# A change to a kernel

A Trainium2 kernel in Tile. Each change is traced through the code before it is run; then its result is given, and at the end why.

## The inputs

From the reference program:

~~~python
D_MODEL = 1024
BATCH = 1
SEQ = 256
DEPTH = 2
CTX_LEN = 256
GRID_W = 64
HEAD_DIM = 64
ATTN_WIDTH = D_MODEL // 2
SGU_WIDTH = D_MODEL // 4
FOURIER_WIDTH = D_MODEL // 4
MIX_WIDTH = ATTN_WIDTH + SGU_WIDTH + FOURIER_WIDTH
N_Q_HEADS = ATTN_WIDTH // HEAD_DIM
N_KV_HEADS = N_Q_HEADS // 4
KV_WIDTH = N_KV_HEADS * HEAD_DIM
SGU_HEAD_DIM = 64
N_SGU_HEADS = SGU_WIDTH // SGU_HEAD_DIM
FOURIER_GROUP_DIM = 64
N_FOURIER_GROUPS = FOURIER_WIDTH // FOURIER_GROUP_DIM
IN_WIDTH = ATTN_WIDTH + 2 * KV_WIDTH + 2 * SGU_WIDTH + FOURIER_WIDTH
Q_END = ATTN_WIDTH
K_END = Q_END + KV_WIDTH
V_END = K_END + KV_WIDTH
U_END = V_END + SGU_WIDTH
G_END = U_END + SGU_WIDTH
WINDOW = 128
BLOCK = 128
CHUNK = 128
D_FF = 4 * D_MODEL
ROPE_THETA = 10000.0
EPS = 1e-6
NEG_INF = -1e30
DEPTH_2 = 1
PLE_DIM = 256
LRU_WIDTH = D_MODEL
LRU_BLOCKS = 8
LRU_BLOCK = LRU_WIDTH // LRU_BLOCKS
CONV_WIDTH = 4
LRU_C = 8.0
LRU_A_MIN = 0.9
LRU_A_MAX = 0.999
GLA_HEADS = 4
GLA_RANK = 16
GLA_TAU = 16.0
def setup_inputs(seed=0):
    out = dict(first_inputs(seed))
    for name, value in second_inputs(seed + 1).items():
        if name != "x":
            out[name + "_2"] = value
    return out
def setup_inputs(seed=0):
    import zlib
    import numpy as np
    out = dict(_drawn_inputs(seed))
    spreads = {}
    factors = {'sink': 8.0,
     'b_sgu': 7.235,
     'g_sgu': 36.945,
     'ln2_g_2': 8.696,
     'ln2_b_2': 8.138,
     'w_ple_gate_2': 23.648,
     'b_ple_gate_2': 200.0,
     'p_2': 5.972,
     'w_ple_2': 5.931}
    for name, (base, spread) in spreads.items():
        noise = np.random.default_rng([zlib.crc32(name.encode()), seed]).standard_normal(out[name].shape)
        drawn = base * np.exp(spread * noise) if base else spread * noise
        out[name] = __import__('jax').numpy.asarray(drawn.astype(out[name].dtype))
    for name, factor in factors.items():
        out[name] = (out[name] * factor).astype(out[name].dtype)
    return out
~~~

## The kernel

This version passes the check below. Parts that the changes do not touch are left out, as marked.

~~~python
import math
from contextlib import ExitStack
import numpy as np
import concourse.bass as bass
import concourse.tile as tile
from concourse import mybir
from concourse._compat import with_exitstack
F32 = mybir.dt.float32
F32R = mybir.dt.float32r
U8 = mybir.dt.uint8
U32 = mybir.dt.uint32
I32 = mybir.dt.int32
AF = mybir.ActivationFunctionType
ALU = mybir.AluOpType
AX = mybir.AxisListType
PSUM = bass.MemoryType.PSUM
P = 128
D = 1024
S = 256
T = 512
KC = 8
NE = 32
CAP = 64
EPS = 1e-6
EPS5 = 1e-5
ALPHA = 2.0 ** 0.25
XS = (256, 512, 1)
CS = (0, 256, 0)
ORDER = ("kv small q a2 t2 a3 t2 a0 t2 a1 t2 t1 u t1 g t2 f dft sx fx sc fc m1x m2x m0x m1c m2c m0c ox oc",
         "small q kv a2 t2 a3 t2 t1 u t1 g t2 f dft sx fx m1x m2x m0x ox")
BIG = 16
LEVELS = (64, 32, 16, 8, 4, 2, 1)
PRM = {}
# ... lines 34 to 41 left out
NPRM = _off
def constants():
# ... lines 44 to 66 left out
    col = np.tile(np.arange(64), 4).astype(f)
# ... lines 68 to 91 left out
    out["iota"] = np.concatenate([np.tile(np.arange(S), (P, 1)), np.arange(P)[:, None]], 1).astype(f)
    return out
def cols(v):
    v = np.asarray(v)
    return v.reshape(-1, P).T
def kmajor(w, n):
    k, m = w.shape
    return np.ascontiguousarray(w.reshape(k // P, P, m // n, n).transpose(2, 1, 0, 3))
def layout(i):
    A = {}
# ... lines 102 to 106 left out
    def put(name, blocks):
        o, n = PRM[name]
        prm[:, o:o + n] = np.concatenate(blocks, 1)
# ... lines 110 to 134 left out
    A["b_sgu"] = i["b_sgu"]
    w2 = i["w_in_2"][0]
    sp = np.cumsum([0, 1024, 1024, 512, 512, 1024, 1024, 16, 1024, 1024])
    seg = [w2[:, sp[n]:sp[n + 1]] for n in range(9)]
    A["w_in2"] = np.concatenate([kmajor(seg[n], 256) for n in (2, 3, 0, 4, 1, 7, 8, 5)])
    A["w_glr"] = np.ascontiguousarray(seg[6].reshape(KC, P, 16).transpose(1, 0, 2))
# ... lines 141 to 156 left out
def bcast(ap, parts):
    return bass.AP(tensor=ap.tensor, offset=ap.offset, ap=[[0, parts]] + list(ap.ap))
class Emit:
    def __init__(self, tc, A, out, cap=CAP):
        self.tc, self.nc, self.A, self.out, self.cap = tc, tc.nc, A, out, cap
        self.flip = 0
    def run(self):
        with ExitStack() as top:
            tc = self.tc
            self.turn = 0
            self.w1 = self.ring(top, "w1", 4, "right")
            self.rings = [self.w1] * 4
            self.cst = top.enter_context(tc.tile_pool(name="cst", bufs=1, side="left"))
            with ExitStack() as sx:
                self.xp = sx.enter_context(tc.tile_pool(name="xp", bufs=1, side="left"))
                self.load_consts()
                with ExitStack() as s1:
                    self.tm = s1.enter_context(tc.tile_pool(name="tm1", bufs=2, side="left"))
                    self.c1 = s1.enter_context(tc.tile_pool(name="c1", bufs=1, side="left"))
                    self.yp = s1.enter_context(tc.tile_pool(name="yp", bufs=3, side="left"))
                    self.wh = s1.enter_context(tc.tile_pool(name="wh1", bufs=3, side="left"))
                    self.ps = s1.enter_context(tc.tile_pool(name="ps1", bufs=2, space=PSUM))
                    self.hp = s1.enter_context(tc.tile_pool(name="hp", bufs=2, side="left"))
                    self.block1()
                self.keep = top.enter_context(tc.tile_pool(name="keep", bufs=1, side="right"))
                self.h1 = self.keep.tile([P, 2, D], F32, name="h1")
                self.io = self.const("iota", [P, S + 1], pool=self.keep)
                self.bu = self.const("b_up", [P, 512], pool=self.keep)
                self.oh0 = self.keep.tile([P, 2, 64], F32, name="oh0")
                s2, s5 = ExitStack(), ExitStack()
                self.late = s2.enter_context(tc.tile_pool(name="late", bufs=1, side="right"))
                self.tm = s2.enter_context(tc.tile_pool(name="tm2", bufs=2, side="right"))
                self.pg = top.enter_context(tc.tile_pool(name="pg", bufs=2, space=PSUM))
                self.ps = s2.enter_context(tc.tile_pool(name="ps2", bufs=3, space=PSUM))
                self.wh = s5.enter_context(tc.tile_pool(name="wh2", bufs=3, side="right"))
                with ExitStack() as s3:
                    self.b2 = s3.enter_context(tc.tile_pool(name="b2", bufs=1, side="left"))
                    self.block2()
            self.w2 = self.ring(top, "w2", 9, "left")
            yp = s5.enter_context(tc.tile_pool(name="y2", bufs=1, side="right"))
            self.y2 = [yp.tile([P, KC, S], F32R, name="y" + e) for e in ("hi", "lo")]
# ... lines 198 to 200 left out
            s5.close()
            self.w3 = self.ring(top, "w3", 5, "left")
            self.tick(5)
            self.block2_end()
# ... lines 205 to 209 left out
    def ring(self, st, name, n, side):
        pool = st.enter_context(self.tc.tile_pool(name=name, bufs=n, side=side))
        return pool
    def const(self, name, shape, dt=F32, pool=None, q=None):
        t = (pool or self.cst).tile(shape, dt, name="c_" + name)
        (q or self.nc.scalar).dma_start(t, self.A[name])
        return t
    def load_consts(self):
        nc, A, cst = self.nc, self.A, self.cst
        self.xT = self.xp.tile([P, KC, T], F32, tag="x", name="xT")
# ... lines 220 to 222 left out
        self.ones = cst.tile([P, P], F32, name="ones")
        nc.vector.memset(self.ones, 1.0)
        self.nhalf = cst.tile([P, 1], F32, name="nhalf")
        nc.vector.memset(self.nhalf, -0.5)
        self.rk = cst.tile([P, 2, NE], F32, name="rk")
        self.G = cst.tile([P, 2, NE], F32, name="G")
        self.GT = cst.tile([NE, S], F32, name="GT")
        self.sp = cst.tile([P, 8], F32, name="sp")
        self.cnt = cst.tile([1, 1], I32, name="cnt")
        self.cum = cst.tile([P, NE], F32, name="cum")
        self.ex = cst.tile([P, NE], F32, name="ex")
        self.num = cst.tile([P, NE], F32, name="num")
        self.perm = cst.tile([P, NE], F32, name="perm")
        self.pi = cst.tile([1, NE], I32, name="pi")
    def block1(self):
        nc, A = self.nc, self.A
        def load(st):
            nc.sync.dma_start(self.xT[:, :, st[0]:st[1]], A["xt"][:, :, st[0]:st[1]])
        def normed(st):
            self.xsum(st)
            R = self.spread(self.rs(self.xs[st[2]], 1.0 / D, EPS))
            x = self.ytile("xn")
            for k in range(KC):
                nc.vector.tensor_mul(x[:, k, :], self.xT[:, k, st[0]:st[1]], R[:, :S])
            return x
# ... lines 248 to 264 left out
    def pr(self, name, n=None, l=0):
        o, w = PRM[name]
        n = n or w
        return self.prm[:, o + l * n:o + l * n + n]
    def mm(self, out, lhsT, rhs, start=True, stop=True):
        self.nc.tensor.matmul(out, lhsT, rhs, start=start, stop=stop)
    def tr(self, out, in_):
        k = in_.shape[0]
        self.nc.tensor.transpose(out, in_, self.ident[:k, :k])
    def add(self, out, a, b):
        self.flip ^= 1
        (self.nc.vector if self.flip else self.nc.gpsimd).tensor_add(out, a, b)
    def bank(self, tag="mm", bufs=None, shape=(P, 512)):
        return self.ps.tile(list(shape), F32, tag=tag, name=tag, bufs=bufs)
    def aux(self):
        return self.bank("aux", 3)
    def gbank(self):
        return self.pg.tile([P, 512], F32, tag="g", name="g")
    def slot(self, pool=None):
        if pool is None:
            pool = self.rings[self.turn % len(self.rings)]
            self.turn += 1
        return pool.tile([P, 2048], F32, tag="raw", name="raw")
    def load(self, src, pool=None):
        raw = self.slot(pool)
        dst = raw
        if len(src.shape) == 3:
            dst = raw.rearrange("p (a b) -> p a b", a=src.shape[1])
        self.nc.sync.dma_start(dst, src)
        return raw
    def weight(self, src, cut):
        raw = self.load(src).rearrange("p (k n) -> p k n", n=src.shape[2])
        k, n = src.shape[1:]
        out = []
        for j in range(2):
            r = raw[:, j * k // 2:(j + 1) * k // 2, :] if cut == 0 else raw[:, :, j * n // 2:(j + 1) * n // 2]
            shape = [P] + list(r.shape[1:])
            hi = self.wh.tile(shape, F32R, tag="whi", name="whi")
            lo = self.wh.tile(shape, F32R, tag="wlo", name="wlo")
# ... lines 304 to 307 left out
    def split(self, f, hi, lo):
        self.nc.scalar.activation(hi, f, AF.Copy)
        self.nc.gpsimd.tensor_sub(lo, f, hi.bitcast(F32))
    def gemm_t(self, out, w, m, h, c0, c1, ks=range(KC), first=True, last=True):
        (wh, wl), (hh, hl) = w, h
        ks = list(ks)
        for i, k in enumerate(ks):
            a, b = wh[:, i, m * P:m * P + P], wl[:, i, m * P:m * P + P]
            self.mm(out, a, hh[:, k, c0:c1], first and i == 0, False)
            self.mm(out, a, hl[:, k, c0:c1], False, False)
            self.mm(out, b, hh[:, k, c0:c1], False, last and i == len(ks) - 1)
    def gemm_2(self, outs, w, h, c0, c1):
        for k in range(KC):
            for p, (wh, wl) in zip(outs, w):
                self.mm(p, wh[:, k, :], h[0][:, k, c0:c1], k == 0, False)
                self.mm(p, wh[:, k, :], h[1][:, k, c0:c1], False, False)
                self.mm(p, wl[:, k, :], h[0][:, k, c0:c1], False, k == KC - 1)
    def gemm_r(self, out, w, h, t0):
        hh, hl = h
        nk = w[0][0].shape[1]
        for j in range(2):
            wh, wl = w[j]
            for i in range(nk):
                k = j * nk + i
                a, b = hh[:, k, t0:t0 + P], hl[:, k, t0:t0 + P]
                self.mm(out, a, wh[:, i, :], k == 0, False)
                self.mm(out, a, wl[:, i, :], False, False)
                self.mm(out, b, wh[:, i, :], False, k == 2 * nk - 1)
    def htiles(self, n=T):
        hi = self.hp.tile([P, KC, n], F32R, tag="H", name="hhi")
        lo = self.hp.tile([P, KC, n], F32R, tag="H", name="hlo")
        return hi, lo
    def ytile(self, name):
        return self.yp.tile([P, KC, S], F32, tag="Y", name=name)
    def cols(self, sums, n=S):
        nt = n // P
        pa = self.aux()
        for q, parts in enumerate(sums):
            for t in range(nt):
                for j, s in enumerate(parts):
                    self.mm(pa[:, q * nt + t:q * nt + t + 1], s[:, t * P:t * P + P], self.ones[:, 0:1], j == 0,
                            j == len(parts) - 1)
        return pa[:, 0:nt * len(sums)]
    def rs(self, src, scale, eps):
        r = self.tm.tile([P, 4], F32, tag="r", name="r", bufs=6)[:, :src.shape[1]]
        self.nc.vector.tensor_scalar(r, src, scale, eps, op0=ALU.mult, op1=ALU.add)
        self.nc.gpsimd.tensor_tensor(r, r, self.nhalf.to_broadcast(list(r.shape)), op=ALU.pow)
        return r
    def rstd(self, parts, n, scale, eps):
        return self.spread(self.rs(self.cols([parts], n), scale, eps))
    def spread(self, r, pb=None):
        if pb is None:
            pb = self.aux()
        for t in range(r.shape[1]):
            self.tr(pb[:, t * P:t * P + P], r[:, t:t + 1].to_broadcast([P, P]))
        return pb
    def square(self, acc, src, n=2):
        nc = self.nc
        k = len(acc)
        if k < n:
            s = self.tm.tile([P, S], F32, tag="acc", name="sacc", bufs=4)
# ... lines 369 to 371 left out
        q = self.tm.tile([P, S], F32, tag="sq", name="sq", bufs=3)
# ... lines 373 to 376 left out
    def xsum(self, st):
        acc = []
        for k in range(KC):
            self.square(acc, self.xT[:, k, st[0]:st[1]])
        self.nc.vector.tensor_copy(self.xs[st[2]], self.cols([acc[:2]]))
    def pre(self, l, n, st, h, R, ks=range(KC)):
# ... lines 383 to 386 left out
        for k in ks:
            t = self.tm.tile([P, S], F32, tag="nf", name="nf")
# ... lines 389 to 393 left out
            if k % 2:
                f = self.tm.tile([P, S], F32, tag="nt", name="f")
# ... lines 396 to 399 left out
    def affine(self, l, n, st, h, x):
        nc = self.nc
        c0, c1, r = st
        g, sh = self.der[l][:, n], self.mod[l][:, 24 * n:24 * n + 8]
        for k in range(KC):
            a, b, hi = g[:, k, r:r + 1], sh[:, k, r:r + 1], h[0][:, k, c0:c1]
            f = self.tm.tile([P, S], F32, tag="nf", name="f")
            nc.scalar.activation(hi, x[:, k, :], AF.Identity, scale=a, bias=b)
            nc.vector.tensor_scalar(f, x[:, k, :], a, b, op0=ALU.mult, op1=ALU.add)
            (nc.gpsimd if k % 2 else nc.vector).tensor_sub(h[1][:, k, c0:c1], f, hi.bitcast(F32))
    def feed(self, sums, l, n, st, k, y, src, more=True):
# ... lines 411 to 414 left out
        if first:
            sums += [self.tm.tile([P, S], F32, tag="acc", name="sum%d" % i, bufs=4) for i in range(3 if more else 1)]
        q = [s if first else self.tm.tile([P, S], F32, tag="sq", name="sq", bufs=3) for s in sums]
# ... lines 418 to 425 left out
    def chain(self, st, y, sums, h=None, nxt=None):
        nc = self.nc
        c0, c1, r = st
        c = self.tm.tile([P, 3, 2], F32, tag="c", name="c")[:, :len(sums)]
# ... lines 430 to 432 left out
        if nxt:
            v = self.tm.tile([P, 2], F32, tag="r", name="v", bufs=6)
# ... lines 435 to 440 left out
        for k in range(KC):
            t = self.tm.tile([P, S], F32, tag="nt", name="nt")
# ... lines 443 to 447 left out
    def ada_setup(self):
        nc, cst = self.nc, self.c1
        sg = cst.tile([P, KC, 2], F32, name="sg")
        nc.scalar.activation(sg, self.cc, AF.Sigmoid)
        self.sil = cst.tile([P, KC, 32], F32, name="sil")
        nc.vector.memset(self.sil, 0.0)
        nc.vector.tensor_mul(self.sil[:, :, 0:2], self.cc, sg)
        self.mod = [cst.tile([P, 48, 2], F32, name="mod%d" % l) for l in range(2)]
        self.xs = [cst.tile([P, 2], F32, name="xs%d" % r) for r in range(2)]
        self.der = [cst.tile([P, 4, KC, 2], F32, name="der%d" % l) for l in range(2)]
    def ada(self, l, *gs):
        nc = self.nc
        for g in gs:
# ... lines 461 to 468 left out
            ev = self.tm.tile([P, T], F32, tag="ev", name="adev", bufs=1)
# ... lines 470 to 481 left out
    def tick(self, n=1):
        for _ in range(n):
            next(self.todo, None)
    def ada_fin(self, l, n):
        nc = self.nc
        name, sec = (("g_pre_mix", 1), ("g_pre_ff", 4), ("g_post_mix", 2), ("g_post_ff", 5))[n]
        gb = self.pr(name, 8, l)[:, :, None].to_broadcast([P, KC, 2])
        nc.vector.scalar_tensor_tensor(self.der[l][:, n], self.mod[l][:, 8 * sec:8 * sec + 8, :],
                                       1.0 if n < 2 else 0.0, gb, op0=ALU.add, op1=ALU.mult)
    def layer(self, l, streams, wkv=None):
        tc, nc, A, h = self.tc, self.nc, self.A, self.h
        with tc.tile_pool(name="mx%d" % l, bufs=1, side="left") as mx:
            m = {}
            for st in streams:
                m[st[2]] = self.ytile("mT")
            self.mixers(l, mx, h, m, wkv, ORDER[l])
        self.ff(l, streams)
    def mixers(self, l, mx, h, m, wkv, order):
# ... lines 500 to 502 left out
        qT = mx.tile([P, 4, T], F32, name="qT")
        kT = mx.tile([P, T], F32, name="kT")
        vt = mx.tile([P, 4, P], F32, name="vt")
        uT = mx.tile([P, 2, T], F32, name="uT")
        gt = mx.tile([P, 4, 256], F32, name="gt")
        ft = mx.tile([P, 4, 256], F32, name="ft")
        sk = mx.tile([P, 8], F32, name="sk")
        am = mx.tile([P, 896], F32, name="am")
        def small():
            nc.sync.dma_start(sk, bcast(A["sink"][l], P))
            nc.sync.dma_start(am, A["amask"])
        tick = self.tick
        def rope(dst):
            pr = self.aux()
            self.mm(pr[:, :256], self.rotT, dst)
            t1 = self.tm.tile([P, S], F32, tag="nt", name="rt")
            t2 = self.tm.tile([P, S], F32, tag="nf", name="rt2")
            nc.gpsimd.tensor_mul(t1, dst, self.rope[:, 0, :])
            nc.vector.tensor_mul(t2, pr[:, :256], self.rope[:, 1, :])
            nc.gpsimd.tensor_add(dst, t1, t2)
        def kv():
            w = wkv or self.weight(A["w_in"][l, 0], 1)
            vT = self.tm.tile([P, T], F32, tag="ev", name="vT", bufs=1)
# ... lines 526 to 550 left out
        def u():
            w = self.weight(A["w_in"][l, 3], 1)
            for j in range(2):
                p = self.bank()[:, :T - c0]
                self.gemm_t(p, w[j], 0, h, c0, T)
                nc.scalar.activation(uT[:, j, c0:T], p, AF.Gelu_apprx_tanh)
        def g():
            w = self.weight(A["w_in"][l, 4], 0)
            for t in range(c0 // P, 4):
                p = self.bank()[:, :256]
                self.gemm_r(p, w, h, t * P)
                nc.scalar.activation(gt[:, t, :], p, AF.Gelu_apprx_tanh)
        def f():
            w = self.weight(A["w_in"][l, 5], 0)
            for t in range(c0 // P, 4):
                p = self.bank()[:, :256]
                self.gemm_r(p, w, h, t * P)
                nc.vector.tensor_copy(ft[:, t, :], p)
        def dft():
            s = self.slot()
            nc.sync.dma_start(s[:, 0:1280], A["dft"])
            nc.sync.dma_start(s[:, 1280:1792].rearrange("p (h q) -> p h q", h=4), A["w_sgu"][l])
            for hd in range(4):
                q = hd % 2
                nc.sync.dma_start(s[64 * q:64 * q + 64, 1792 + P * (hd // 2):1920 + P * (hd // 2)],
                                  bcast(A["b_sgu"][l, hd], 64))
            self.dft = s
        def fourier(st):
            s = self.dft
            self.fourier(st, ft, s[:, 0:1024].rearrange("p (t n) -> p t n", t=2),
                         s[:, 1024:1280].rearrange("p (t n) -> p t n", t=2), m[st[2]])
        def sgu(st):
            s = self.dft
            self.sgu(mx, st, gt, uT, s[:, 1280:1792].rearrange("p (h q) -> p h q", h=4),
                     s[:, 1792:2048].rearrange("p (h q) -> p h q", h=2), self.pr("g_sgu", 2, l), m[st[2]])
        def out(st):
            y, sums = self.ytile("yT"), []
            for c in range(4):
                w = self.weight(A["w_out"][l, c], 1)
                for j in range(2):
                    p = self.bank()[:, :S]
                    self.gemm_t(p, w[j], 0, h, st[0], st[1])
                    self.feed(sums, l, 2, st, 2 * c + j, y, p)
            self.chain(st, y, sums, h, (l, 1))
# ... lines 595 to 607 left out
    def attend(self, mx, t, qT, kT, vt, sk, am, m):
# ... lines 609 to 613 left out
        for g in range(4):
# ... lines 615 to 617 left out
            s = mx.tile([P, 2, 512], F32, tag="s", name="s", bufs=2)
            z = mx.tile([P, 16], F32, tag="z", name="z", bufs=2)
# ... lines 620 to 639 left out
            if g % 2 == 0:
                pT = mx.tile([P, 8, 2, P], F32, tag="pT", name="pT", bufs=2)
# ... lines 642 to 660 left out
    def sgu(self, mx, st, gt, uT, ws, bs, gs, mT):
# ... lines 662 to 664 left out
        z = mx.tile([P, 8], F32, name="gst", tag="gst", bufs=2)
        for t in range(2):
            sq = self.tm.tile([P, 256], F32, tag="nf", name="gsq")
# ... lines 668 to 673 left out
        for hp in range(2):
# ... lines 675 to 679 left out
            tmp = self.tm.tile([P, S], F32, tag="nt", name="st")
# ... lines 681 to 684 left out
    def fourier(self, st, ft, dft_s, dft_c, mT):
        nc = self.nc
        for c in range(2):
            p = self.bank()
            for t in range(2):
                self.mm(p, ft[:, st[0] // P + t, c * P:c * P + P], dft_s[:, t, :], t == 0, t == 1)
            a = self.tm.tile([P, T], F32, tag="ev", name="fa", bufs=1)
            nc.scalar.activation(a, p, AF.Copy)
            p2 = self.bank()[:, :S]
            self.mm(p2, dft_c[:, 0, :], a[:, 0:256], True, False)
            self.mm(p2, dft_c[:, 1, :], a[:, 256:512], False, True)
            nc.vector.tensor_copy(mT[:, 6 + c, :], p2)
    def merge(self, l, mT, st, h, a, b):
        nc = self.nc
        gm = self.pr("g_mix", 8, l)
        c0, c1, _ = st
        acc = []
        for k in range(a, b):
            self.square(acc, mT[:, k, :])
        R = self.rstd(acc[:2], S, 1.0 / ((b - a) * P), EPS)
        for k in range(a, b):
            f = self.tm.tile([P, S], F32, tag="nf", name="nf")
            nc.vector.scalar_tensor_tensor(f, mT[:, k, :], gm[:, k:k + 1], R[:, 0:S], op0=ALU.mult, op1=ALU.mult)
            self.split(f, h[0][:, k, c0:c1], h[1][:, k, c0:c1])
    def ff(self, l, streams):
        tc, nc, A, h = self.tc, self.nc, self.A, self.h
        NG = 8
        both = len(streams) == 2
        lo, hi = (0, T) if both else (256, T)
        with tc.tile_pool(name="ffp%d" % l, bufs=2, side="left") as fp:
            at = {}
            def atile(g):
                if g not in at:
                    at[g] = (fp.tile([P, 4, T], F32R, tag="ah", name="ah"),
                             fp.tile([P, 4, T], F32R, tag="al", name="al"))
                return at[g]
            def up(g, c0, c1):
                ah, al = atile(g)
                n = c1 - c0
                for c in range(2):
# ... lines 725 to 728 left out
                    for j in range(2):
# ... lines 730 to 735 left out
                        r = fp.tile([P, T], F32, tag="rl", name="rl")[:, :n]
                        f = fp.tile([P, T], F32, tag="rf", name="rf")[:, :n]
# ... lines 738 to 786 left out
    def block2(self):
        tc, nc, A, bp = self.tc, self.nc, self.A, self.b2
        sm = self.const("smask", [P, 2, S], pool=bp)
        wg = self.const("w_glr", [P, KC, 16], pool=bp)
        gw = bp.tile([16, 512], F32, tag="E", name="gw")
        nc.scalar.dma_start(gw, A["gla_w"])
        x = self.xT[:, :, 256:512]
        def b4(name, bufs=1):
            return bp.tile([P, 4, S], F32, tag=name, name=name, bufs=bufs)
# ... lines 796 to 803 left out
        for k in range(KC):
            self.mm(pg[:16, :S], wg[:, k, :], x[:, k, :], k == 0, k == KC - 1)
        gl = self.tm.tile([16, S], F32, tag="nt", name="gl")
        nc.scalar.activation(gl, pg[:16, :S], AF.Copy)
# ... lines 808 to 813 left out
        xc = self.xp.tile([P, KC, S], F32, tag="x", name="xc")
        ya = self.ya = self.late.tile([P, KC, S], F32, name="ya")
# ... lines 816 to 830 left out
        lw = bp.tile([P, 2, 8, P], F32, tag="b8", name="lw", bufs=2)
        nc.scalar.dma_start(lw, A["lru_w"])
        cw, cb = self.pr("conv_w"), self.pr("conv_b")
        def conv(m, p):
            xp = bp.tile([P, S + 4], F32, tag="xp", name="xp", bufs=2)
            nc.gpsimd.memset(xp[:, 0:4], 0.0)
            nc.scalar.activation(xp[:, 4:], p, AF.Copy)
            o = xc[:, m, :]
            nc.vector.tensor_scalar(o, xp[:, 1:1 + S], cw[:, m:m + 1], cb[:, m:m + 1], op0=ALU.mult, op1=ALU.add)
            for j in range(1, 4):
                nc.vector.scalar_tensor_tensor(o, xp[:, 1 + j:1 + j + S], cw[:, 8 * j + m:8 * j + m + 1], o,
                                               op0=ALU.mult, op1=ALU.add)
        proj(conv, 4)
        self.lru(b4, lw, xc, ya)
        v = bp.tile([P, 2, D], F32, tag="b8", name="v", bufs=2)
# ... lines 846 to 868 left out
    def block2_gates(self):
        nc, ya, o = self.nc, self.ya, self.o
        def times(y, f):
            def evac(m, p):
                t = self.tm.tile([P, S], F32, tag="nt", name="tt")
                nc.scalar.activation(t, p, f)
                nc.vector.tensor_mul(y[:, m, :], y[:, m, :], t)
            return evac
        def step(evac):
            for c in range(4):
                self.proj(lambda m, p: evac(2 * c + m, p), 1)
                self.tick()
# ... lines 881 to 884 left out
        def silu(m, p):
            t = self.tm.tile([P, S], F32, tag="nt", name="sg")
            nc.scalar.activation(t, p, AF.Sigmoid)
            u = self.tm.tile([P, S], F32, tag="nf", name="su")
            nc.vector.tensor_mul(u, p, t)
            nc.gpsimd.tensor_mul(u, o[:, m, :], u)
            nc.vector.tensor_add(u, ya[:, m, :], u)
            self.split(u, yh[:, m, :], yl[:, m, :])
        step(silu)
        t = self.tm.tile([1, 4], F32, tag="r", name="ex", bufs=6)
        nc.scalar.activation(t[:, 0:1], self.ident[0:1, 0:1], AF.Exp)
    def ahead(self):
        w1, w2, w3, w4 = (lambda: self.w1), (lambda: self.w2), (lambda: self.w3), (lambda: self.w4)
        pools = iter([w2] * 9 + [w1] * 4 + [w3] * 5 + [w4] * 2 + [w2] * 4)
        self.W = {0: ([], []), 1: ([], [])}
        for _ in range(7):
            yield
        for e in range(2):
            for k in range(KC):
                self.W[e][0].append(self.up_chunk(NE - 1 - e, k, next(pools)()))
                yield
            for c in range(4):
                self.W[e][1].append(self.dn_chunk(NE - 1 - e, c, next(pools)()))
                yield
    def hsplit(self, name):
        return tuple(self.late.tile([P, KC, S], F32R, tag="H", name=name + e, bufs=2) for e in ("hi", "lo"))
    def block2_out(self):
        nc, A = self.nc, self.A
        yh, yl = self.y2
        xt = self.h1
        for nh in range(2):
            pt = [self.bank(), self.bank()]
            for kh in range(2):
                w = self.weight(A["w_out2"][kh, nh], 0)
                if nh == 1 and kh == 1:
                    self.tick(4)
                for t in range(2):
                    for j in range(2):
                        for i in range(2):
                            k = 4 * kh + 2 * j + i
                            a, b = yh[:, k, t * P:t * P + P], yl[:, k, t * P:t * P + P]
                            self.mm(pt[t], a, w[j][0][:, i, :], k == 0, False)
                            self.mm(pt[t], a, w[j][1][:, i, :], False, False)
                            self.mm(pt[t], b, w[j][0][:, i, :], False, k == KC - 1)
            for t in range(2):
                d = xt[:, t, 512 * nh:512 * nh + 512]
                nc.vector.scalar_tensor_tensor(d, d, ALPHA, pt[t], op0=ALU.mult, op1=ALU.add)
    def block2_end(self):
        nc, lp, xt = self.nc, self.late, self.h1
        hT = lp.tile([P, KC, S], F32, tag="H", name="h1T", bufs=2)
# ... lines 935 to 937 left out
        g, be = self.pr("ln1_g"), self.pr("ln1_b")
# ... lines 939 to 953 left out
    def norm_tok(self, out, src):
        nc = self.nc
        z = self.tm.tile([P, 16], F32, tag="bn", name="bn", bufs=2)
        for j in range(2):
            nc.vector.bn_stats(z[:, 6 * j:6 * j + 6], src[:, 512 * j:512 * j + 512])
        mv = z[:, 12:14]
        nc.vector.bn_aggr(mv, z[:, 0:12].rearrange("p (a b) -> p a b", b=6))
        r = z[:, 14:15]
        nc.vector.tensor_scalar(r, mv[:, 1:2], EPS5, None, op0=ALU.add)
        nc.gpsimd.tensor_tensor(r, r, self.nhalf, op=ALU.pow)
        nc.vector.tensor_scalar(out, src, mv[:, 0:1], r, op0=ALU.subtract, op1=ALU.mult)
    def gla(self, b4, q, k, b64, b128, v):
        nc, bp = self.nc, self.b2
        gf = bp.tile([P, len(LEVELS), P], F32, tag="K", name="gf", bufs=4)
        nc.scalar.dma_start(gf, self.A["gmask"])
        gm = bp.tile([P, len(LEVELS), P], U8, name="gm")
        nc.gpsimd.tensor_copy(gm, gf)
        S0 = [bp.tile([P, 4, P], F32, name="S%d" % t) for t in range(2)]
        S1 = bp.tile([P, 4, P], F32, name="S10")
        def scores(out, a, b, tj, ti):
            for hd in range(4):
                self.mm(out[:, hd * P:hd * P + P], a[:, hd, tj * P:tj * P + P], b[:, hd, ti * P:ti * P + P])
# ... lines 976 to 981 left out
        QK = [(b4("K", 4), b4("K", 4)) for _ in range(2)]
        for n, L in enumerate((128,) + LEVELS):
# ... lines 984 to 997 left out
            Q, K = QK[n % 2]
# ... lines 999 to 1015 left out
        o = self.o = self.late.tile([P, KC, S], F32, name="o")
# ... lines 1017 to 1029 left out
        for hp in range(2):
            R = self.rstd([acc[:, 2 * hp:2 * hp + 2, :].rearrange("p a b -> p (a b)")], 512, 1.0 / 256, EPS5)
# ... lines 1032 to 1062 left out
    def decay(self):
        nc = self.nc
        lam = self.pr("lam")
        z = self.tm.tile([P, 64], F32, tag="ev", name="lam", bufs=1)
        e, w, w2, s, mn = (z[:, 8 * i:8 * i + 8] for i in range(5))
        nc.scalar.activation(e, lam, AF.Abs)
        nc.scalar.activation(e, e, AF.Exp, scale=-1.0)
        nc.vector.tensor_scalar(w, e, 2.0, None, op0=ALU.add)
        nc.vector.reciprocal(w, w)
        nc.vector.tensor_mul(w, w, e)
        nc.vector.tensor_mul(w2, w, w)
        nc.vector.tensor_scalar(s, w2, 1.0 / 19, 1.0 / 17, op0=ALU.mult, op1=ALU.add)
        for m in (15, 13, 11, 9, 7, 5, 3, 1):
            nc.vector.tensor_mul(s, s, w2)
            nc.vector.tensor_scalar(s, s, 1.0 / m, None, op0=ALU.add)
        nc.vector.tensor_mul(s, s, w)
        nc.vector.tensor_scalar(mn, lam, 0.0, 8.0, op0=ALU.min, op1=ALU.mult)
        nc.vector.scalar_tensor_tensor(self.sp, s, 16.0, mn, op0=ALU.mult, op1=ALU.subtract)
    def router(self, bp, hT):
# ... lines 1082 to 1084 left out
        io = bp.tile([P, NE], F32, name="iorev")
        nc.vector.tensor_scalar(io, self.io[:, 0:NE], -1.0, float(NE - 1), op0=ALU.mult, op1=ALU.add)
        br = bp.tile([P, NE], F32, name="brow")
        nc.scalar.dma_start(br, bcast(A["b_router"][0], P))
        lg = bp.tile([P, 2, NE], F32, name="lg")
        ix = bp.tile([P, 2, 8], U32, name="ix")
        xf = bp.tile([P, 2, 8], F32, name="xf")
        M = bp.tile([P, 2, NE], F32, name="M")
        m8 = self.m8 = self.keep.tile([P, 2, 8], F32, name="m8")
        oh = self.oh = self.keep.tile([P, 2, 4, NE], F32, name="ohr")
# ... lines 1095 to 1122 left out
    def gates(self, mp, pt):
        nc, m8, oh, G = self.nc, self.m8, self.oh, self.G
        g4 = mp.tile([P, 2, 8], F32, tag="g4", name="g4", bufs=1)
# ... lines 1126 to 1135 left out
    def order(self, mp):
        nc, rk, G, num, perm, io = self.nc, self.rk, self.G, self.num, self.perm, self.io
        z = mp.tile([P, 512], F32, tag="gc", name="oz", bufs=1)
        u = mp.tile([P, 512], F32, tag="uc", name="ou", bufs=1).bitcast(U32)
        both, tmp = (z[:, 160 * i:160 * i + 160].rearrange("p (a e) -> p a e", e=NE) for i in range(2))
        at, n, c8, val = z[:, 320:352], z[:, 352:384], z[:, 384:392], z[:, 392:402].rearrange("p (a b) -> p a b", b=5)
# ... lines 1142 to 1171 left out
    def up_chunk(self, e, k, pool=None):
        return self.load(self.A["w_up"][e][k * P:k * P + P, :], pool)
    def dn_chunk(self, e, c, pool=None):
        return self.load(self.A["w_down"][e][2 * c * P:2 * c * P + 2 * P, :].rearrange("(i p) d -> p i d", p=P), pool)
    def start(self, sel):
        pu = [self.gbank() for g in range(2)]
        for g in range(2):
            for h in range(2):
                self.mm(pu[g][64 * h:64 * h + self.cap, :], sel(2 * g + h).to_broadcast([P, self.cap]), self.bu, True, False)
        return pu
    def moe(self, st):
        tc, nc, A, C = self.tc, self.nc, self.A, self.cap
        mp = st.enter_context(tc.tile_pool(name="moe", bufs=2, side="right"))
        mc = st.enter_context(tc.tile_pool(name="moec", bufs=1, side="right"))
        pa = st.enter_context(tc.tile_pool(name="pacc", bufs=1, space=PSUM))
        ps = st.enter_context(tc.tile_pool(name="pmoe", bufs=2, space=PSUM))
        self.ps = ps
        self.tm = mp
        w1, w2, w3, w4 = self.w1, self.w2, self.w3, self.w4
        self.rings, self.turn = [w2] * 5 + [w1] * 4 + [w3] * 5 + [w4] * 2 + [w2] * 4, 0
        def aux():
            return ps.tile([P, 512], F32, tag="aux", name="aux", bufs=2)
        io, bu = self.io, self.bu
        W = {e: (up.__getitem__, dn.__getitem__) for e, (up, dn) in self.W.items()}
        acc = [[pa.tile([P, 512], F32, name="acc%d%d" % (t, hh)) for hh in range(2)] for t in range(2)]
        g1, b1 = self.pr("ln1_g"), self.pr("ln1_b")
        rows = self.const("rows", [40, P], pool=mc)
        def row(i, h):
            p = aux()
            for k in range(4):
                j = 8 * i + 4 * h + k
                self.mm(p[:, k * P:k * P + P], self.ident[:40, j:j + 1].to_broadcast([40, P]), rows)
            return p
        def gather(rk, n, out):
            w = n * C
            oh = mp.tile([P, 2, 4 * C], F32, tag="oh", name="oh", bufs=1)[:, :, :w]
# ... lines 1208 to 1211 left out
            xg = mp.tile([P, KC, 256], F32, tag="xg", name="xg")[:, :, :w]
            out.append(xg)
            for k in range(0, KC, 2):
                p = aux()
                for j in range(2):
                    for t in range(2):
                        self.mm(p[:, j * w:j * w + w], self.h1[:, t, (k + j) * P:(k + j) * P + P], oh[:, t, :],
                                t == 0, t == 1)
                a, b = slice(k, k + 1), slice(k + 1, k + 2)
                nc.scalar.activation(xg[:, k, :], p[:, 0:w], AF.Identity, scale=g1[:, a], bias=b1[:, a])
                nc.vector.tensor_scalar(xg[:, k + 1, :], p[:, w:2 * w], g1[:, b], b1[:, b], op0=ALU.mult, op1=ALU.add)
                yield
        def gathered(rk, n):
            out = []
            for _ in gather(rk, n, out):
                pass
            return out[0]
        def block(sets, W, sel, first=False, last=False, out=None, mid=None):
            up, dn = W
            gTs, aTs = [], []
            for rk, G, xg, o in sets:
                pu = sel if type(sel) is list else self.start(sel)
                for k in range(KC):
                    wk = up(k)
                    for g in range(2):
                        for h in range(2):
                            self.mm(pu[g][64 * h:64 * h + C, :], xg[:, k, o:o + C],
                                    wk[:, g * D + h * 512:g * D + h * 512 + 512], False, k == KC - 1)
                go = mp.tile([P, 2, 2, 64], F32, tag="go", name="go", bufs=1)
                pg = aux()
                if C < 64:
                    nc.gpsimd.memset(go, 0.0)
                for t in range(2):
                    nc.vector.tensor_scalar(go[:, t, :, :C], io[:, None, 0:C].to_broadcast([P, 2, C]),
                                            rk[:, t, :], G[:, t, :], op0=ALU.is_equal, op1=ALU.mult)
                    self.tr(pg[:, t * P:t * P + P], go[:, t].rearrange("p a b -> p (a b)"))
                gT = mp.tile([P, S], F32, tag="gT", name="gT")
                nc.scalar.activation(gT, pg[:, 0:S], AF.Copy)
                gTs.append(gT)
                gc = mp.tile([P, 512], F32, tag="gc", name="gc", bufs=1)
                sg = mp.tile([P, 512], F32, tag="sg", name="sg", bufs=1)
                uc = mp.tile([P, 512], F32, tag="uc", name="uc", bufs=1)
                if C < 64:
                    for z in (gc, uc):
                        nc.gpsimd.memset(z, 0.0)
                for h in range(2) if C < 64 else (0,):
                    sl = slice(64 * h, 64 * h + C) if C < 64 else slice(0, P)
                    nc.vector.tensor_scalar(gc[sl], pu[0][sl, :], 7.0, None, op0=ALU.min)
                    nc.vector.tensor_scalar(uc[sl], pu[1][sl, :], 7.0, -7.0, op0=ALU.min, op1=ALU.max)
                nc.scalar.activation(sg, gc, AF.Sigmoid, scale=1.702)
                nc.vector.scalar_tensor_tensor(uc, uc, 1.0, gc, op0=ALU.add, op1=ALU.mult)
                nc.vector.tensor_mul(uc, uc, sg)
                if mid:
                    mid()
                p = aux()
                for c in range(4):
                    self.tr(p[:, c * P:c * P + P], uc[:, c * P:c * P + P])
                aT = mp.tile([P, 4, 2, 64], F32, tag=("aT", "gc")[len(aTs)], name="aT", bufs=1)
                nc.scalar.activation(aT.rearrange("p c h s -> p (c h s)"), p, AF.Copy)
                aTs.append(aT)
            pds = [aux() for _ in sets]
            for k in range(KC):
                wk = dn(k // 2) if k % 2 == 0 else wk
                for aT, pd in zip(aTs, pds):
                    for h in range(2):
                        self.mm(pd[64 * h:64 * h + 64, :], aT[:, k % 4, k // 4, :],
                                wk[:, (k % 2) * D + 512 * h:(k % 2) * D + 512 * h + 512], k == 0, k == KC - 1)
            for gT, pd in zip(gTs, pds):
                y = mp.tile([P, 512], F32, tag="sg", name="y", bufs=1)
                nc.vector.tensor_copy(y, pd)
                for t in range(2):
                    po = acc[t]
                    if out is not None:
                        po = [self.gbank() for h in range(2)]
                    for h in range(2):
                        self.mm(po[h], gT[64 * h:64 * h + 64, t * P:t * P + P], y[64 * h:64 * h + 64, :], first, last)
                        if out is not None:
                            d = out[:, t, 512 * h:512 * h + 512]
                            nc.vector.tensor_add(d, d, po[h])
        def ahead(e):
            ev = nc.values_load(self.pi[0:1, e:e + 1], engines=[mybir.EngineType.SP], min_val=0, max_val=NE - 1)
            up, dn = [self.up_chunk(ev, k) for k in range(KC)], [self.dn_chunk(ev, c) for c in range(4)]
            W[e] = up.__getitem__, dn.__getitem__
        def rest():
            num = mc.tile([P, 4], F32, name="num")
            ctr, ei, exi, off = (num[:, i:i + 1] for i in range(4))
            w, b = mc.tile([P, NE], F32, name="wsel"), mc.tile([P, NE], F32, name="bsel")
            rg = mc.tile([P, 2, 2], F32, name="rg")
            sel = mc.tile([P, 4], F32, name="sel")
            idx = mc.tile([1, 1], I32, name="idx")
            nc.vector.memset(ctr, 0.0)
            exm = mc.tile([P, NE], F32, name="exm")
            nc.vector.tensor_copy(exm, self.ex)
            nc.vector.tensor_scalar(exm[:, BIG:BIG + 1], exm[:, BIG:BIG + 1], -1.0, None, op0=ALU.add)
            def pick(out, src):
                nc.vector.tensor_mul(b, src, w)
                nc.vector.tensor_reduce(out, b, axis=AX.X, op=ALU.add)
            def item():
                nc.vector.tensor_scalar(b, self.ex, ctr, None, op0=ALU.is_gt)
                nc.vector.scalar_tensor_tensor(w, self.cum, ctr, b, op0=ALU.is_gt, op1=ALU.subtract)
                pick(ei, self.perm)
                nc.vector.tensor_copy(idx, ei[0:1, :])
                pick(exi, exm)
                nc.vector.tensor_sub(off, ctr, exi)
                nc.vector.tensor_scalar(off, off, 1.0, float(C), op0=ALU.add, op1=ALU.mult)
                for t in range(2):
                    pick(rg[:, 0, t:t + 1], self.rk[:, t, :])
                    pick(rg[:, 1, t:t + 1], self.G[:, t, :])
                nc.vector.tensor_scalar(rg[:, 0, :], rg[:, 0, :], off, None, op0=ALU.subtract)
                for q in range(4):
                    nc.vector.tensor_scalar(sel[:, q:q + 1], ei, float(NE * q), io[:, S:S + 1], op0=ALU.add,
                                            op1=ALU.is_equal)
            item()
            num_items = nc.values_load(self.cnt[0:1, 0:1], min_val=0, max_val=4 * S // (C + 1))
            with tc.For_i(0, num_items, 1):
                ev = nc.values_load(idx[0:1, 0:1], engines=[mybir.EngineType.SP], min_val=0, max_val=NE - 1)
                rk = rg[:, 0, :, None]
                block([(rk, rg[:, 1, :, None], gathered(rk, 1), 0)], (lambda k: self.up_chunk(ev, k, w2), lambda c: self.dn_chunk(ev, c, w2)),
                      lambda q: sel[:, q:q + 1], True, True, x2)
                nc.vector.tensor_scalar(ctr, ctr, 1.0, None, op0=ALU.add)
                item()
        def tail():
            wl, pt = self.slot(), self.slot()[:, 0:2 * S].rearrange("p (k s) -> p k s", k=2)
            nc.sync.dma_start(wl, A["w_ple"].rearrange("p a b -> p (a b)"))
            nc.sync.dma_start(pt, A["p_t"])
            r0, r1, pw = (self.slot(w3) for _ in range(3))
            x2 = self.slot(w4).rearrange("p (t d) -> p t d", t=2)
            nc.sync.dma_start(r1[:NE, 0:D], A["b_down"])
            nc.sync.dma_start(r1[0:1, D:2 * D], A["rows"][32:40, :].rearrange("(o a) b -> o (a b)", o=1))
            pw = pw.rearrange("p (t d) -> p t d", t=2)
            self.rings = [w2] * 9 + [w1] * 4 + [w3] * 2 + [w4]
            yield
            for h in range(2):
                s = slice(512 * h, 512 * h + 512)
                for i in range(2):
                    p = row(i, h)
                    for t in range(2):
                        if i == 0:
                            nc.vector.scalar_tensor_tensor(x2[:, t, s], self.h1[:, t, s], ALPHA, p, op0=ALU.mult, op1=ALU.mult)
                        else:
                            nc.vector.scalar_tensor_tensor(x2[:, t, s], p, ALPHA, x2[:, t, s], op0=ALU.mult, op1=ALU.add)
            for t in range(2):
                for h in range(2):
                    self.mm(acc[t][h], self.GT[:, t * P:t * P + P], r1[:NE, 512 * h:512 * h + 512], False, False)
            for t in range(2):
                for h in range(2):
                    p = aux()
                    for k in range(2):
                        self.mm(p, pt[:, k, t * P:t * P + P], wl[:, k * D + 512 * h:k * D + 512 * h + 512], k == 0, k == 1)
                    nc.scalar.activation(pw[:, t, 512 * h:512 * h + 512], p, AF.Copy)
            rw = (r0[:, 0:D], r0[:, D:2 * D])
            for i in range(2):
                for h in range(2):
                    nc.scalar.activation(rw[i][:, 512 * h:512 * h + 512], row(2 + i, h), AF.Copy)
            yield rw, r1[0:1, D:2 * D], pw, x2
        p = aux()
        for t in range(2):
            for h in range(2):
                self.mm(p[64 * h:64 * h + 64, :], self.oh0[:, t, :], self.h1[:, t, 512 * h:512 * h + 512], t == 0, t == 1)
        r = mp.tile([P, 512], F32, tag="sg", name="r", bufs=1)
        nc.scalar.activation(r[:, 0:256], p[:, 0:256], AF.Copy)
        nc.vector.tensor_copy(r[:, 256:512], p[:, 256:512])
        p = aux()
        for c in range(4):
            self.tr(p[:, c * P:c * P + P], r[:, c * P:c * P + P])
        xg = mp.tile([P, KC, 256], F32, tag="xg", name="xg")[:, :, :C]
        for k in range(KC):
            i = P * (k % 4) + 64 * (k // 4)
            a = slice(k, k + 1)
            if k % 2:
                nc.vector.tensor_scalar(xg[:, k, :], p[:, i:i + C], g1[:, a], b1[:, a], op0=ALU.mult, op1=ALU.add)
            else:
                nc.scalar.activation(xg[:, k, :], p[:, i:i + C], AF.Identity, scale=g1[:, a], bias=b1[:, a])
        self.gates(mp, aux())
        self.order(mp)
        sp = mc.tile([P, 4, NE], F32, name="sp")
        for q in range(4):
            nc.vector.tensor_scalar(sp[:, q, :], self.perm, float(NE * q), io[:, S:S + 1], op0=ALU.add, op1=ALU.is_equal)
        rb = mc.tile([P, 2, 1], F32, name="rb")
        nc.vector.tensor_scalar(rb, self.rk[:, :, BIG:BIG + 1], -float(C), None, op0=ALU.add)
        nx, e0 = [], 0
        for e in range(NE):
            sets = [(self.rk[:, :, e:e + 1], self.G[:, :, e:e + 1], xg, (e - e0) * C)]
            if e == BIG:
                sets.append((rb, sets[0][1], xb, 0))
            if e == 0:
                more = gather(self.rk[:, :, 1:4], 3, nx)
            elif e % 4 == 1 and e + 3 < NE:
                more = gather(self.rk[:, :, e + 3:e + 7], 4, nx)
            steps = 4 if e == 0 else (0, 2, 1, 1)[e % 4]
            def mid():
                for _ in range(steps):
                    next(more, None)
            block(sets, W.pop(e), (lambda q: sp[:, q, e:e + 1]) if e else self.pu, e == 0, e == NE - 1, mid=mid)
            if e == 0 or e % 4 == 3 and e + 1 < NE:
                xg, e0 = nx[0], e + 1
                nx = []
            if e == 0:
                self.tick(4)
            elif e < NE - 1:
                ahead(e + 1)
            if e == NE - 2:
                wg = [[self.slot() for nh in range(2)] for kh in range(2)]
                for kh in range(2):
                    for nh in range(2):
                        nc.sync.dma_start(wg[kh][nh], A["w_gate"][kh, nh].rearrange("p a b -> p (a b)"))
            if e == BIG - 1:
                xb = gathered(rb, 1)
            if e == NE - 4:
                last = tail()
                next(last)
            elif e == NE - 3:
                rw, bg, pw, x2 = next(last)
        rest()
        pz = [[self.gbank() for h in range(2)], [aux() for h in range(2)]]
        hT = [mp.tile([P, KC, 256], F32, tag="xg", name="h2T")[:, :, 0:P] for t in range(2)]
        for h in range(2):
            self.mm(pz[0][h], self.ones[0:1, :], bg[:, 512 * h:512 * h + 512], True, False)
        for t in range(2):
            n = x2[:, t, :]
            for h in range(2):
                s = slice(512 * h, 512 * h + 512)
                nc.vector.tensor_add(n[:, s], n[:, s], acc[t][h])
            self.norm_tok(n, n)
        for t in range(2):
            n = x2[:, t, :]
            for c in range(2):
                p = pa.tile([P, 512], F32, name="acc%d%d" % (t, c))
                for b in range(4):
                    self.tr(p[:, b * P:b * P + P], n[:, (4 * c + b) * P:(4 * c + b) * P + P])
                for b in range(4):
                    k = 4 * c + b
                    nc.scalar.activation(hT[t][:, k, :], p[:, b * P:b * P + P], AF.Identity,
                                         scale=self.pr("ln2_g")[:, k:k + 1], bias=self.pr("ln2_b")[:, k:k + 1])
            nc.gpsimd.tensor_mul(n, n, rw[0])
            nc.gpsimd.tensor_add(n, n, rw[1])
        for h in range(2):
            self.mm(pz[1][h], self.ones[0:1, :], bg[:, 512 * h:512 * h + 512], True, False)
        for t in range(2):
            for h in range(2):
                p = pz[t][h]
                for k in range(KC):
                    self.mm(p, hT[t][:, k, :], wg[k // 4][h][:, (k % 4) * 512:(k % 4) * 512 + 512], False, k == KC - 1)
                s = slice(512 * h, 512 * h + 512)
                z = mp.tile([P, 512], F32, tag=("sg", "uc")[h], name="z", bufs=1)
                nc.scalar.activation(z, p, AF.Sigmoid)
                nc.vector.tensor_mul(z, z, pw[:, t, s])
                nc.vector.tensor_add(z, z, x2[:, t, s])
                nc.sync.dma_start(self.out[t * P:t * P + P, s], z)
def kernel(**inputs):
    import concourse.bacc as _bacc
    from concourse.bass_utils import run_bass_kernel_spmd as _run
    arrays = layout({k: np.asarray(v) for k, v in inputs.items()})
    nc = _bacc.Bacc("TRN2", target_bir_lowering=False, num_devices=1)
    A = {n: nc.dram_tensor(n, a.shape, mybir.dt.from_np(a.dtype), kind="ExternalInput").ap() for n, a in arrays.items()}
    out = nc.dram_tensor("out", (S, D), F32, kind="ExternalOutput").ap()
    with tile.TileContext(nc) as tc:
        Emit(tc, A, out).run()
    r = _run(nc, [arrays], core_ids=[0])
    return r.results[0]["out"].reshape(1, S, D)
~~~

## The check

Each version is built for the chip and then run in the instruction-level simulator with its race detector on. The run must end, and the outputs must be finite and agree with the reference within bounds. A version can fail by a data race, a semaphore race, a deadlock, NaN or inf, wrong values, a read of memory that it has not written, or a refusal by the build. The simulator fills memory that was never written with NaN and refuses most reads of bytes that still belong to an earlier tile. Tile gives a tile its slot at its first write; tiles of one tag take their slots in the order in which the code first writes them, while other ready work may be reordered; a deadlock over slots is found when the kernel is built.

## Change 1, to the kernel above

~~~diff
--- before.py
+++ after.py
@@ -1411,7 +1411,7 @@
             elif e < NE - 1:
                 ahead(e + 1)
             if e == NE - 2:
-                wg = [[self.slot() for nh in range(2)] for kh in range(2)]
+                wg = [[self.slot((w1, w1, w1, w2)[2 * kh + nh]) for nh in range(2)] for kh in range(2)]
                 for kh in range(2):
                     for nh in range(2):
                         nc.sync.dma_start(wg[kh][nh], A["w_gate"][kh, nh].rearrange("p a b -> p (a b)"))
~~~

### Trace

1. The diff has one hunk. In `if e == NE - 2:` the four `wg` tiles no longer come from `self.slot()` on the ring; they name pools w1, w1, w1, w2. Tag "raw", shape `[P, 2048]` F32, the four `w_gate` DMAs and the final matmuls are unchanged. `self.turn` no longer advances by 4 there.

2. Which pools did the ring give before? From `moe`, the ring has 20 entries: w2 at 0-4, w1 at 5-8, w3 at 9-13, w4 at 14-15, w2 at 16-19. `ahead(2)` starts at turn 0, with 12 turns per expert. `ahead(29)` runs at e=28 on turns 324-335, entries 4-15: one w2, four w1, five w3, two w4. `tail` then takes `wl`, `pt` at 336, 337, both w2, and sets a 16-entry ring `[w2] * 9 + [w1] * 4 + [w3] * 2 + [w4]`. `ahead(30)`: turns 338-349, entries 2-13: seven w2, four w1, one w3. `ahead(31)`: turns 350-361, entries 14, 15, 0-9: one w3, one w4, nine w2, one w1. The old `wg` took entries 10-13: w1, w1, w1, w3. So only `wg[1][1]` moves, from w3 to w2.

3. Does the lost advance of `turn` shift a later tile? After e=30, printed slot calls are in `rest`, through `up_chunk(ev, k, w2)` and `dn_chunk(ev, c, w2)`; a named pool skips the turn. Expert 31 calls no `ahead`. Nothing shifts.

4. w1 holds 4: expert 31's last down chunk and three `wg` tiles. Expert 30's four are read in `block(30)`, which the code places earlier. These three are as before.

5. w2 has 9 slots (`self.ring(top, "w2", 9, "left")`). When `wg[1][1]` is written, expert 31 owns nine: up chunks 2-7 and down chunks 0-2. The tenth tile must wait for a reader in `block(31)`, which stands later in the code. Is that a cycle? The `wg[1][1]` DMA is the last of four on sync and needs up chunk 2 released. Its readers are the k=2 matmuls of `block(31)`, which need expert 31's loads, all issued ahead on the same queue. `block(31)` starts no DMA, since `ahead` is skipped and the gather generators have run out. No PE instruction reads `wg` before the closing matmuls. The wait therefore ends.

6. Can the builder place a write whose slot is freed by later code? The base already asks for it: `nc.sync.dma_start(r1[:NE, 0:D], A["b_down"])` runs at e=28, while expert 29 owns all five w3 slots, read only in `block(29)` afterwards. That passes through the same dependency shape: SP waits while PE proceeds.

7. `wg[1][1]` stays alive through `rest()`. Each trip of the `For_i` asks w2 for eight up and four down chunks. With one slot held, eight remain. The up chunks take all eight; down chunk 0 waits for up chunk 0, read by the k=0 matmuls, which need no down chunk. Chunks 1-3 follow likewise. First, middle and last trips are alike, since each trip's chunks are all consumed in it.

8. That needs slots picked from those free, not in strict rotation, or a chunk could land on the live `wg[1][1]` and never start. Look at base w3: in write order from e=28 it has r1, expert 30's chunk, `pw`, `r0`, expert 31's chunk, then the old `wg[1][1]`, the sixth on five slots. Rotation would give it r1's slot, which lives until `bg` is read after the loop. Expert 30's chunk, read in `block(30)`, is the free one. Free selection likely holds.

9. Are bytes read before arrival or overwritten? The w2 tile is written whole: `w_gate[kh, nh]` folds to 4 × 512 = 2048 columns, matching `wg[k // 4][h][:, (k % 4) * 512:...]`. The Trainium skill says a DMA's data has landed only once the full semaphore increment has arrived; the tile dependency puts that wait before the matmuls. The expert 31 matmuls reading the old bytes complete before the DMA begins, through the slot release. Values are the same, and no space is added.

10. w3 now keeps one more slot free, harmlessly. The parts left out of `run` could only add w4's size, which does not bear on this. The riskiest access is the `wg[1][1]` load into w2, behind `block(31)` and across the loop; it is closed by the k=2 matmul of `block(31)` freeing a slot, and by eight slots sufficing for `for k in range(KC)`. The forecast is a pass, with a small residue for a slot deadlock.

Verdict before the run: it passes the check (chance of passing: 90 in 100).

### Result

The version deadlocked.

~~~text
DeadlockException: Deadlock detected!
Tile raw_16613 (needed by I-16553, BassTileLoopBlock from kernel.py::1326) is waiting for a slot of tag 'raw' (without tag= or offset=, a tile's tag is its name) of pool 'w2' (bufs=9); only 1 of that tag's slots is held (by raw_16418), but this control-flow block can't start until as many are free as its body uses.
If the tiles on a line above must be live at the same time, raise bufs= for their tag or give some of them another tag.
  line 1468, in kernel: with tile.TileContext(nc) as tc:
~~~

## Trying a fix

The message stops `BassTileLoopBlock`: tag `raw` of `w2` has `bufs=9`, and one slot is held by `raw_16418`, while the block needs as many free as its body uses. Step 7 counted eight slots as enough because chunks recycle inside a trip. The body asks `w2` for `KC` = 8 up chunks and 4 down chunks; 12 exceed 9, so the block evidently claims the whole pool before it starts. The change put `wg[1][1]` there, likely `raw_16418`, and its readers stand after `rest()`, so it cannot free the slot first. One repair is to keep every tile that outlives the loop out of `w2`. Pool `w1` has four slots, is unused in the loop, and holds three `wg` tiles plus expert 31's last down chunk, which `block(31)` frees. Returning to `w3` would undo the move.

~~~diff
--- before.py
+++ after.py
@@ -1412,5 +1412,5 @@
                 ahead(e + 1)
             if e == NE - 2:
-                wg = [[self.slot((w1, w1, w1, w2)[2 * kh + nh]) for nh in range(2)] for kh in range(2)]
+                wg = [[self.slot(w1) for nh in range(2)] for kh in range(2)]
                 for kh in range(2):
                     for nh in range(2):
~~~

With all four `wg` tiles in `w1`, `w2` is empty of long-lived tiles once `block(31)` has read its chunks, so the loop can claim nine slots. The new risk is the fourth `w1` tile: it waits for expert 31's down chunk 3, read by the k=6 and k=7 matmuls of `block(31)`. All of that expert's loads precede the `wg` loads on sync, so no cycle appears. The count is exactly four of four, and nothing later asks for `w1`. Chance of passing: 92 in 100.

The patched version passed the check.

The pass confirms that the loop starts once no `wg` tile is left in `w2`, and that the fourth `w1` tile finds a slot; the patched version was not run on a chip. It cures the fault. It gives up the `w2` placement, and the `wg[1][1]` load now waits for the k=7 down matmuls of `block(31)`, not for its k=2 up matmuls. Loading `wg[1][1]` after `rest()` is another possible repair, which was not run; it gives up loading the tile ahead of the loop.

## Why change 1 failed

A `tc.For_i` body is scheduled as one unit: as the message says, it starts only when as many slots of a tag are free as the body uses. A tile written before the loop and last read after it, by work that depends on the loop, can therefore not share a tag of a pool when the body needs all of that tag's slots, since its release would wait for the loop. Before the change the lines were protected because the ring gave `wg[1][1]` a slot of `w3`, a pool from which the loop takes nothing.

On a chip. The build stops while the instructions are being ordered, so no program exists and nothing reaches a chip.

The trace in hindsight. Step 7 went wrong. It saw the held slot and the twelve tiles, then let the chunks reuse slots one at a time: "The up chunks take all eight; down chunk 0 waits for up chunk 0". That is how straight-line code is ordered. It was assumed, not checked, that a `For_i` body draws slots the same way from a pool partly held outside. Step 10 repeated the error in "eight slots sufficing for `for k in range(KC)`".

The printed code gave a warning: apart from `w2`, which the loop names, the tail's long-lived tiles `r0`, `r1`, `pw` and `x2` all sit in `w3` or `w4`, and the `wg` tiles before the change in `w1` and `w3`. The `w2` tiles `wl` and `pt` are last read before the loop.

Step 2's turn counts recount correctly, and step 5 is right that `block(31)` frees a slot; neither concerns the loop's entry. The patched version rests on the same kind of release, for a slot of `w1`, and it passed.

To carry over. When a change puts a tile that is written before a Tile control-flow block, such as `For_i`, and read only after it, into a pool that the block's body allocates from, count the slots free at the block's entry against the body's use of that tag, taken up to `bufs`. Reuse of slots within a trip does not lower that demand below `bufs` here: 12 tiles on 9 slots did not start with 8 free.
